# A change to a kernel

A Trainium2 kernel in raw Bass. Each change is traced through the code before it is run; then its result is given, and at the end why.

## The inputs

From the reference program:

~~~python
D_MODEL = 1024
BATCH = 1
SEQ = 256
DEPTH = 2
N_A_LAYERS = DEPTH // 2
N_B_LAYERS = DEPTH - N_A_LAYERS
ALPHA = (2.0 * DEPTH) ** 0.25
BETA = (8.0 * DEPTH) ** -0.25
LN_EPS = 1e-5
ROPE_THETA = 10000.0
NEG = -1e30
RET_HEADS = 4
RET_DK = D_MODEL // RET_HEADS
RET_DV = 2 * RET_DK
RET_CHUNK = 128
NSA_HEADS = 16
NSA_GROUPS = 4
NSA_REP = NSA_HEADS // NSA_GROUPS
NSA_DH = D_MODEL // NSA_HEADS
KV_W = NSA_GROUPS * NSA_DH
CMP_LEN = 32
CMP_STRIDE = 16
CMP_HIDDEN = 256
SLC_BLOCK = 64
SLC_TOPK = 16
WINDOW = 512
Q_BLOCK = 128
FORCE_BONUS = 1e3
N_EXPERTS = 16
N_EXPERT_GROUPS = 4
EXPERTS_PER_GROUP = N_EXPERTS // N_EXPERT_GROUPS
TOP_K = 2
D_EXPERT = 512
DEPTH_2 = 1
A_HEADS = 4
A_QK_DIM = 64
A_V_DIM = 2 * A_QK_DIM
A_WIDTH = A_HEADS * A_V_DIM
B_PAIRS = ((128, 1), (512, 4), (2048, 16))
B_GROUPS = len(B_PAIRS)
B_HEADS = 4
B_HEAD_DIM = 128
B_WIDTH = B_HEADS * B_HEAD_DIM
B_BLOCK = 128
A_Q_COLS = A_HEADS * 2 * A_QK_DIM
A_K_COLS = A_HEADS * 2 * A_QK_DIM
def setup_inputs(seed=0):
    out = dict(first_inputs(seed))
    for name, value in second_inputs(seed + 1).items():
        if name != "x":
            out[name + "_2"] = value
    return out
def setup_inputs(seed=0):
    import zlib
    import numpy as np
    out = dict(_drawn_inputs(seed))
    spreads = {}
    factors = {'cmp_pe_k': 8.0, 'cmp_k_w1': 3.35, 'cmp_k_w2': 3.041, 'conv_b_2': 7.004}
    for name, (base, spread) in spreads.items():
        noise = np.random.default_rng([zlib.crc32(name.encode()), seed]).standard_normal(out[name].shape)
        drawn = base * np.exp(spread * noise) if base else spread * noise
        out[name] = __import__('jax').numpy.asarray(drawn.astype(out[name].dtype))
    for name, factor in factors.items():
        out[name] = (out[name] * factor).astype(out[name].dtype)
    return out
~~~

## The kernel

This version passes the check below. Parts that the changes do not touch are left out, as marked.

~~~python
from contextlib import ExitStack
import concourse.bass as bass
from concourse import mybir
F32 = mybir.dt.float32
F32R = mybir.dt.float32r
I32 = mybir.dt.int32
ALU = mybir.AluOpType
ACT = mybir.ActivationFunctionType
AX = mybir.AxisListType
P = 128
D = 1024
SEQ = 256
TT = SEQ // P
DC = D // P
DEPTH = 2
# ... lines 16 to 24 left out
E, E_GROUPS, D_EXP = 16, 4, 512
# ... lines 26 to 38 left out
SLOTS = 64
PER = 4
C_ID, C_ROW, C_BEFORE, C_ONES, C_COL, C_I16, C_I4, C_FOLD, C_END = 0, 128, 448, 576, 580, 584, 600, 604, 668
# ... lines 42 to 45 left out
class Order:
    def __init__(self, eng, sem):
        self.eng, self.sem, self.n = eng, sem, 0
    def __call__(self, ins):
        self.n += 1
        ins.then_inc(self.sem, 1)
    def wait(self):
        self.eng.wait_ge(self.sem, self.n)
    def then(self, ins):
        self(ins)
        self.wait()
# ... lines 57 to 63 left out
        self.name, self.inbox = name, inbox
        self.turn = self.stage = self.hand = self.unit = self.params = 0
        self.pt_a = self.pt_v = 0
def block_program(nc, a, out):
    with ExitStack() as ctx:
        def sem(name):
            return ctx.enter_context(nc.semaphore(name))
# ... lines 71 to 76 left out
        def keep(name, shape, dt):
            t = nc.alloc_sbuf_tensor_at(name, shape, dt, offset=cursor[0])
            cursor[0] += size_of(shape)
            return t
        raw_at = cursor[0]
        raw = keep("raw", [P, RAWS, KC, BW], F32)
        wlo = nc.alloc_sbuf_tensor_at("wlo", [P, RAWS, KC, BW], F32R, offset=raw_at)
        whi = keep("whi", [P, HIGHS, KC, BW], F32R)
        more_raw = nc.alloc_sbuf_tensor_at("more_raw", [P, RING, KC, BW], F32, offset=raw_at)
        more_wlo = nc.alloc_sbuf_tensor_at("more_wlo", [P, RING, KC, BW], F32R, offset=raw_at)
# ... lines 87 to 92 stand in the diff
        th_at = cursor[0]
        th = keep("th", [P, DC, SEQ], F32R)
        tl = keep("tl", [P, DC, SEQ], F32R)
        small = keep("small", [P, 256], F32)
        flag_i = keep("flag_i", [P, 8], I32)
# ... lines 98 to 102 left out
        class Arena:
            def __init__(self, at=arena):
                self.at = at
            def __call__(self, name, shape, dt=F32, at=None):
                if at is None:
                    at = self.at
                    self.at += size_of(shape)
                assert at + size_of(shape) <= nc.sbuf_usable_end, name
# ... lines 111 to 119 stand in the diff
        ret_qkT = A("ret_qkT", [P, 16, SEQ])
        ret_c = A("ret_c", [P, R_END])
        ret_sd = A("ret_sd", [P, 2, 3, P], at=th_at)
# ... lines 123 to 125 left out
        A = Arena()
        xn_h = A("xn_h", [P, TT, D], F32R)
        xn_l = A("xn_l", [P, TT, D], F32R)
# ... lines 129 to 138 stand in the diff
        y_at = A.at
        y_h = A("y_h", [P, 2, BW], F32R)
        y_l = A("y_l", [P, 2, BW], F32R)
        route = A("route", [P, 8, TT, E])
        pairs = A("pairs", [P, 8, TT, E_GROUPS])
# ... lines 144 to 150 stand in the diff
        more_xg_l = B("more_xg_l", [P, DC, P], F32R)
        more_pick = B("more_pick", [P, TT, P], F32R)
        more_silu = B("more_silu", [P, D_EXP])
# ... lines 154 to 160 stand in the diff
        n_k = A("n_k", [P, TT, BW])
        n_q = A("n_q", [P, 2, TT, BW])
# ... lines 163 to 200 left out
        A = Arena()
# ... lines 202 to 217 left out
        A = Arena(part_at)
# ... lines 219 to 229 left out
        A = Arena()
# ... lines 231 to 239 left out
        stage_done = sem("stage_done")
        value_w1_in = sem("value_w1_in")
        ret_gates = sem("ret_gates")
        raw_ready = [sem(f"raw_ready{i}") for i in range(RAWS)]
        hi_done, lo_done, block_used, acc_free = (sem(n) for n in ("hi_done", "lo_done", "block_used", "acc_free"))
        x_in, consts_in, params_in = sem("x_in"), sem("consts_in"), sem("params_in")
        turned, turned_hi, turned_lo = sem("turned"), sem("turned_hi"), sem("turned_lo")
        vector_order, scalar_order = sem("vector_order"), sem("scalar_order")
        to_scalar, to_vector, to_tensor = sem("to_scalar"), sem("to_vector"), sem("to_tensor")
        flag_ready, out_ready, out_done = sem("flag_ready"), sem("out_ready"), sem("out_done")
        att_scores, att_max, att_probs, att_turned, att_pt_a, att_pt_v, att_pv, att_out = (
            sem("att_" + n) for n in ("scores", "max", "probs", "turned", "pt_a", "pt_v", "pv", "out"))
# ... lines 252 to 257 stand in the diff
            sem("nsa_cmp_" + n) for n in ("scores", "top", "exp", "scaled", "turned", "pt", "mask"))
        nsa_out_hi, nsa_out_lo = sem("nsa_out_hi"), sem("nsa_out_lo")
# ... lines 260 to 271 stand in the diff
                self.raw, self.wlo, self.whi, self.raws, self.highs = raw, wlo, whi, RAWS, HIGHS
                self.raw_ready, self.hi_done, self.lo_done, self.block_used = raw_ready, hi_done, lo_done, block_used
        class Sweep:
            def __init__(self, tag, ring):
                self.raw, self.wlo, self.whi, self.raws, self.highs = more_raw, more_wlo, more_whi, RING, RING
                (self.silu_done, self.h_done, self.gathered, self.xg_hi, self.xg_lo, self.h_turned, self.h_hi,
                 self.h_lo, self.y_hi, self.y_lo, self.wg_done, self.wg_out, self.pick_ready, self.pickT_ready,
                 self.scattered) = (sem(f"{n}_{tag}") for n in moe_names)
                self.raw_ready, self.hi_done, self.lo_done, self.block_used = ring
                self.slots_up, self.slots_out = (sem(f"{n}_{tag}") for n in ("slots_up", "slots_out"))
        ring = (raw_ready, hi_done, lo_done, block_used)
        sweep_first = Ring(*ring)
        sweep_second = [Sweep(f"second{i}", ([sem(f"raw_ready{k}_second{i}") for k in range(RING)],
                                             sem(f"hi_done_second{i}"), sem(f"lo_done_second{i}"),
                                             sem(f"block_used_second{i}"))) for i in range(DEPTH)]
# ... lines 287 to 322 left out
        def stage_end(eng, st, stages=None):
            st.stage += 1
            eng.drain().then_inc(stage_done, 1)
            eng.wait_ge(stage_done, 3 * st.stage)
        def inbox(eng, st):
            st.hand += 1
            eng.wait_ge(st.inbox, st.hand)
        def hand(eng, s):
            eng.drain().then_inc(s, 1)
# ... lines 332 to 353 left out
        def split_hi(act, s, b, turn, kc=KC, wide=BW):
# ... lines 355 to 358 left out
            nc.scalar.activation(s.whi[:, high, 0:kc, 0:wide], s.raw[:, slot, 0:kc, 0:wide],
                                 ACT.Copy).then_inc(s.hi_done, 1)
        def split_lo(dve, s, b, turn, kc=KC, wide=BW):
            slot, high = b % s.raws, b % s.highs
            dve.wait_ge(s.hi_done, b + 1 + RING * turn)
            nc.vector.tensor_tensor(s.wlo[:, slot, 0:kc, 0:wide], s.raw[:, slot, 0:kc, 0:wide],
                                    s.whi[:, high, 0:kc, 0:wide], ALU.subtract).then_inc(s.lo_done, 1)
# ... lines 366 to 446 left out
        def turn_vector(dve, st, hi, lo, chunks):
            for c in range(0, chunks, 2):
# ... lines 449 to 452 left out
                else:
                    nc.vector.tensor_tensor(lo[:, c:c + 2, :].rearrange("p c t -> p (c t)"), PS[:, (c // 2) % 8, :],
                                            hi[:, c:c + 2, :].rearrange("p c t -> p (c t)"),
                                            ALU.subtract).then_inc(turned_lo, 1)
        def root_scalar(act, st, cols):
            inbox(act, st)
            nc.scalar.activation(small[:, cols], small[:, cols], ACT.Sqrt).then_inc(to_vector, 1)
# ... lines 460 to 530 left out
        def retention_vector(dve, st, o):
# ... lines 532 to 545 left out
            for h in range(RET_H):
# ... lines 547 to 559 left out
                for qt in range(TT):
                    nc.vector.tensor_scalar(ret_o[:, qt, h, :], PS[:, 2 + 2 * (h % 2) + qt, :],
                                            small[:, 2 * qt:2 * qt + 1], small[:, 8 + qt:9 + qt],
                                            ALU.subtract, ALU.mult).then_inc(ret_out, 1)
# ... lines 564 to 574 left out
        def router_tensor_logits(pe, st):
            for c in range(DC):
                for i, (w, x) in enumerate(((rwh, th), (rwl, th), (rwh, tl))):
# ... lines 578 to 610 stand in the diff
                return v.broadcast_to(list(shape))
            inbox(dve, st)
            o.then(nc.vector.tensor_tensor(score, affinity, rb[:, :].unsqueeze(1).broadcast_to([P, TT, E]), ALU.add))
            s4 = score.rearrange("p t (g e) -> p t g e", e=E_PER)
# ... lines 615 to 626 left out
            top = [tops[:, i] for i in range(4)]
# ... lines 628 to 643 left out
            for k in range(2):
                o.then(nc.vector.tensor_reduce(top[0], rt1, AX.X, ALU.max))
                o.then(nc.vector.tensor_tensor(rt2, rt1, wide(top[0], P, TT, E), ALU.is_ge))
                o.then(nc.vector.tensor_scalar(rt3, rt2, -99.0, 99.0, ALU.mult, ALU.add))
                o.then(nc.vector.tensor_tensor(rt2, rt3, i16, ALU.add))
                o.then(nc.vector.tensor_reduce(top[1], rt2, AX.X, ALU.min))
                if k == 0:
                    o.then(nc.vector.tensor_tensor(picked, i16, wide(top[1], P, TT, E), ALU.is_equal))
# ... lines 652 to 675 stand in the diff
                return W[e] if isinstance(e, int) else W[bass.ds(e, 1)].rearrange("a k n -> (a k) n")
            g, u, d = of(gate), of(up), of(down)
# ... lines 678 to 681 left out
        def neighbours(t, tt):
            return t[:, tt, :].rearrange("p (h q c) -> p h c q", h=2, c=KC)
        def straight(t, tt):
            return t[:, tt, :].rearrange("p (h c q) -> p h c q", h=2, c=KC)
# ... lines 686 to 702 left out
        def slots_scalar(act, s):
            for half in range(2):
                act.wait_ge(s.slots_up, half + 1)
                for i in range(4):
                    e = 8 * half + 2 * i
                    nc.scalar.activation(slot_of[:, e:e + 2, :].rearrange("p e t -> p (e t)"), PS[:, 4 + i, :],
                                         ACT.Copy).then_inc(s.slots_out, 1)
# ... lines 710 to 725 left out
        def paired_tensor(pe, s, layer):
            b0, v0, f0 = moe_b0[layer], E * layer, E * layer
            ring = sweep_first
            def gather(g, j, bank):
                pe.wait_ge(s.pick_ready, PER * layer + g + 1)
# ... lines 731 to 746 left out
            def rows_of(e, c0):
                return lambda c: xg[:, (e // PER) % 2, c0 + c, e % PER].rearrange("p a s -> p (a s)")
            def hidden(c):
                return hT[:, c].rearrange("p a s -> p (a s)")
# ... lines 751 to 778 stand in the diff
            gather(1, 0, 7)
            slot_weights(0, 6)
            gate(0)
            for e in range(E):
                v = v0 + e
                up_bank, fold_bank = 5 + e % 2, 6 - e % 2
# ... lines 785 to 792 stand in the diff
                    pe.wait_ge(s.y_lo, 2 * v)
# ... lines 794 to 801 stand in the diff
                                     start=True, stop=True)
                pe.wait_ge(s.up_out, v + 1)
                for f in range(4):
                    m = nc.tensor.matmul(PS[:, fold_bank, SEQ + f * SLOTS:SEQ + (f + 1) * SLOTS],
# ... lines 806 to 813 left out
                if g < E // PER:
                    pe.wait_ge(s.xg_lo, f0 + PER * g + j + 1)
                product(7, e, 5, hidden, True, True)
            scatter(E - 1)
        def paired_scalar(act, s, layer):
            b0, v0, f0 = moe_b0[layer], E * layer, E * layer
# ... lines 820 to 824 left out
            def xg_high(g, j, bank):
                act.wait_ge(s.gathered, f0 + PER * g + j + 1)
                nc.scalar.activation(xg[:, g % 2, 2 * j:2 * j + 2, :, 0, :].rearrange("p c e s -> p (c e) s"),
                                     PS[:, bank, :].rearrange("p (n s) -> p n s", s=SLOTS), ACT.Copy).then_inc(s.xg_hi, 1)
            def y(e, half, bank):
                if e >= 1:
                    act.wait_ge(s.scattered, v0 + e)
                act.wait_ge(s.wg_out, v0 + e + 1)
                used(e, 5 - half)
                nc.scalar.activation(y_h[:, half, :], PS[:, bank, :], ACT.Identity,
                                     scale=w_slot[:, e:e + 1]).then_inc(s.y_hi, 1)
            def gate_out(e):
                used(e, 1)
# ... lines 838 to 848 stand in the diff
                v = v0 + e
                n = paired_splits(e)
                up_bank, fold_bank = 5 + e % 2, 6 - e % 2
# ... lines 852 to 857 stand in the diff
                    act.wait_ge(s.folded, v)
                nc.scalar.activation(up_s[:, :], PS[:, up_bank, :], ACT.Copy).then_inc(s.up_out, 1)
                g, j = fill_of(e)
                if g < E // PER:
# ... lines 862 to 869 left out
                nc.scalar.activation(hT[:, :, 0, :], silu[:, :, :], ACT.Copy).then_inc(s.h_hi, 1)
# ... lines 871 to 877 left out
        def paired_vector(dve, s, layer):
            b0, v0, f0 = moe_b0[layer], E * layer, E * layer
# ... lines 880 to 893 stand in the diff
                nc.vector.tensor_tensor(o, PS[:, bank, :].rearrange("p (n s) -> p n s", s=SLOTS), h,
                                        ALU.subtract).then_inc(s.xg_lo, 1)
            def y(e, half, bank):
                dve.wait_ge(s.y_hi, 2 * (v0 + e) + 2 - half)
                nc.vector.scalar_tensor_tensor(y_l[:, half, :], PS[:, bank, :], w_slot[:, e:e + 1], y_h[:, half, :],
                                               ALU.mult, ALU.subtract).then_inc(s.y_lo, 1)
# ... lines 900 to 907 stand in the diff
            split(3)
            xg_low(1, 0, 7)
            slot_weights(0, 6)
            split(4)
            for e in range(E):
                v = v0 + e
                n = paired_splits(e)
                up_bank, fold_bank = 5 + e % 2, 6 - e % 2
                if e >= 1:
# ... lines 917 to 923 stand in the diff
                    xg_low(g, j, 7)
                dve.wait_ge(s.folded, v + 1)
                dve.wait_ge(s.silu_done, v + 1)
                nc.vector.tensor_tensor(silu[:, :, :].rearrange("p f s -> p (f s)"),
                                        silu[:, :, :].rearrange("p f s -> p (f s)"), PS[:, fold_bank, SEQ:2 * SEQ],
                                        ALU.mult).then_inc(s.h_done, 1)
                split(n[2])
                dve.wait_ge(s.h_hi, v + 1)
                nc.vector.tensor_tensor(hT[:, :, 1, :], silu[:, :, :], hT[:, :, 0, :], ALU.subtract).then_inc(s.h_lo, 1)
# ... lines 933 to 939 stand in the diff
        def sweep_sync(sp, s, layer, b0):
            def body(e, first, last):
                for i, src in enumerate(expert_blocks(layer, e)):
# ... lines 943 to 949 left out
        def sweep_tensor(pe, s, b0, v0):
# ... lines 951 to 966 left out
            def scatter(v):
                pe.wait_ge(s.pickT_ready, v)
                pe.wait_ge(s.y_lo, 2 * v)
# ... lines 970 to 974 left out
                last.then_inc(s.scattered, 1)
            def body(e, first, last_one):
                v = v0 + e
                blk = [at_block(b0, i, e) for i in range(6)]
                pe.wait_ge(s.xg_lo, 2 * v + 2)
                if not first:
                    pe.wait_ge(s.y_lo, 2 * v - 1)
                product(4, *blk[0], 0, more_xg_h, more_xg_l, True, False)
                product(4, *blk[1], 4, more_xg_h, more_xg_l, False, True)
                if not first:
                    pe.wait_ge(s.y_lo, 2 * v)
# ... lines 986 to 989 left out
                m.then_inc(s.wg_done, 1)
                product(5, *blk[2], 0, more_xg_h, more_xg_l, True, False)
                product(5, *blk[3], 4, more_xg_h, more_xg_l, False, True)
                pe.wait_ge(s.wg_out, v + 1)
                if not last_one:
                    pe.wait_ge(s.pick_ready, v + 2)
# ... lines 996 to 1006 left out
            pe.wait_ge(s.pick_ready, v0 + 1)
# ... lines 1008 to 1011 left out
        def sweep_scalar(act, s, b0, v0):
            def xg(n, half):
                act.wait_ge(s.gathered, n)
                nc.scalar.activation(more_xg_h[:, 4 * half:4 * half + 4, :].rearrange("p c j -> p (c j)"),
                                     PS[:, 6 + half, :], ACT.Copy).then_inc(s.xg_hi, 1)
            def y(v, half, b, turn):
                act.wait_ge(s.block_used, b + 1 + RING * turn)
                nc.scalar.activation(y_h[:, half, :], PS[:, 5 - half, :], ACT.Identity,
                                     scale=w_slot[:, 0:1]).then_inc(s.y_hi, 1)
            def body(e, first, last_one):
# ... lines 1022 to 1034 left out
                nc.scalar.activation(more_hT_h[:, :, :].rearrange("p f j -> p (f j)"), PS[:, 4, :],
                                     ACT.Copy).then_inc(s.h_hi, 1)
                if not last_one:
                    split_hi(act, s, *blk[7])
                act.wait_ge(s.wg_out, v + 1)
                if not first:
                    act.wait_ge(s.scattered, v)
# ... lines 1042 to 1052 left out
        def sweep_vector(dve, s, b0, v0, part):
            slots = cst[:, C_ROW + SLOTS + P * part:C_ROW + SLOTS + P * part + P]
            def xg(n, half):
                dve.wait_ge(s.xg_hi, n)
                nc.vector.tensor_tensor(more_xg_l[:, 4 * half:4 * half + 4, :].rearrange("p c j -> p (c j)"),
                                        PS[:, 6 + half, :],
                                        more_xg_h[:, 4 * half:4 * half + 4, :].rearrange("p c j -> p (c j)"),
                                        ALU.subtract).then_inc(s.xg_lo, 1)
# ... lines 1061 to 1064 left out
            def selection(e):
                for tt in range(TT):
                    mine = slot_no[:, tt, e:e + 1] if isinstance(e, int) else slot_no[:, tt, bass.ds(e, 1)]
                    last = nc.vector.tensor_scalar(more_pick[:, tt, :], slots, mine, None, ALU.is_equal)
                last.then_inc(s.pick_ready, 1)
# ... lines 1070 to 1109 left out
        class Unit:
# ... lines 1111 to 1117 left out
            def scores_at(self, i, k):
                bank, at = (k, 0) if self.apart else (k // 2, (k % 2) * SEQ)
# ... lines 1120 to 1169 left out
        def attention_scalar(act, st, units, buf):
            t, pt, top, sums = buf[0:4]
# ... lines 1172 to 1197 left out
        def attention_vector(dve, st, o, units, buf):
            t, pt, top, sums, coef, rec = buf
# ... lines 1200 to 1280 left out
        def nsa_turn_scalar(act, st):
            for c in range(0, 20, 2):
                st.turn += 1
                act.wait_ge(turned, st.turn)
                bank = PS[:, (c // 2) % 8, :]
# ... lines 1286 to 1390 left out
        def nsa_attention_tensor(pe):
            units = nsa_units()
            def scores(i):
# ... lines 1394 to 1397 left out
                nc.tensor.matmul(PS[:, i % 3, :], n_qT[:, pair, tt * P:(tt + 1) * P], keys, start=True, stop=False,
                                 skip_group_check=True)
# ... lines 1400 to 1402 left out
                nc.tensor.matmul(nsa_seg_bank(i, units[i])[:, :, w - P:w], ident_r[:, :],
                                 n_mask[:, :].unsqueeze(1).broadcast_to([P, n, P]), start=False, stop=True,
                                 skip_group_check=True).then_inc(nsa_scores, 1)
# ... lines 1406 to 1451 left out
        def nsa_attention_scalar(act):
            units = nsa_units()
            def probs(i):
# ... lines 1455 to 1458 left out
                bank = nsa_seg_bank(i, units[i])
                for k in range(n):
                    last = nc.scalar.activation(n_p[:, i % 3, k * w:(k + 1) * w], bank[:, k, :], ACT.Exp,
                                                bias=n_top[:, i % 3, k:k + 1], accum_out=n_sum[:, i % 3, k:k + 1])
# ... lines 1463 to 1487 left out
        def nsa_attention_vector(dve, o):
            units = nsa_units()
            def top(i):
# ... lines 1491 to 1649 left out
        def ff_scalar(act, st):
            def evacuate(j, turn):
                if j % 2 == 0 and j > 0:
                    act.wait_ge(ff_product, j // 2)
                for m in range(4):
                    k, c = ff_place(j, m)
                    n = conv_coef(j, m)
                    last = nc.scalar.activation(
                        ff_u[:, k, c, :], PS[:, 2 * (j % 3) + m // 2, (m % 2) * SEQ:(m % 2 + 1) * SEQ], ACT.Identity,
                        scale=conv_c[:, 2, n:n + 1], bias=conv_c[:, 3, n:n + 1])
                    if m % 2:
                        last.then_inc(conv_first, 1)
                if j % 2 or j == 10:
# ... lines 1663 to 1667 left out
                    nc.scalar.activation(ffT_h[:, 4 * pair:4 * pair + n, :], ff_a[:, 0:n, :],
                                         ACT.Copy).then_inc(ff_hi, 1)
            return evacuate
        def ff_vector(dve, st, o):
            def evacuate(j, turn):
                for half in range(2):
# ... lines 1674 to 1685 left out
                    nc.vector.drain().then_inc(conv_done, 1)
                    nc.vector.drain().then_inc(acc_free, 1)
# ... lines 1688 to 1722 left out
                (conv_in[0:2 * FFC, CONV_W, :], a["conv_b_2"][0].rearrange("(c p) -> c p", p=P))]
        def moe_layer_tensor(pe, st, layer):
# ... lines 1725 to 1732 stand in the diff
            with pe.If(crowded > 0):
                slots_tensor(pe, sweep_second[layer])
                sweep_tensor(pe, sweep_second[layer], 0, 0)
                sweep_tensor(pe, sweep_second[layer], RING * E, E)
            stage_end(pe, st)
            stage_end(pe, st)
        def moe_layer_scalar(act, st, layer):
            params(act, st, norm_params(a["ln_ffn_g"][layer], a["ln_ffn_b"][layer]))
# ... lines 1741 to 1755 stand in the diff
            with act.If(crowded > 0):
                slots_scalar(act, sweep_second[layer])
                sweep_scalar(act, sweep_second[layer], 0, 0)
                sweep_scalar(act, sweep_second[layer], RING * E, E)
            stage_end(act, st)
            for b in range(AHEAD):
                split_hi(act, sweep_first, moe_b0[layer] + RING * E + b, 0)
            root_scalar(act, st, slice(8, 10))
# ... lines 1764 to 1780 stand in the diff
            with dve.If(crowded > 0):
                dve.wait_ge(sweep_second[layer].slots_out, 8)
                sweep_vector(dve, sweep_second[layer], 0, 0, 0)
                sweep_vector(dve, sweep_second[layer], RING * E, E, 1)
            stage_end(dve, st)
# ... lines 1786 to 1793 left out
        def moe_layer_sync(sp, layer):
            paired_sync(sp, layer)
            sp.wait_ge(flag_ready, layer + 1)
            crowded = sp.value_load(flag_i[0:1, 0:1], min_val=0, max_val=1)
            with sp.If(crowded > 0):
                sp.wait_ge(block_used, moe_b0[layer] + RING * E)
                sweep_sync(sp, sweep_second[layer], layer, 0)
                sweep_sync(sp, sweep_second[layer], layer, RING * E)
                sp.wait_ge(sweep_second[layer].block_used, 2 * RING * E)
        block = ctx.enter_context(nc.Block())
# ... lines 1804 to 1808 left out
        def _(pe):
# ... lines 1810 to 1867 left out
        def _(act):
# ... lines 1869 to 1877 left out
            act.dma_start(X[:, :, :], a["x"].rearrange("b (t p) d -> p (b t) d", p=P)).then_inc(x_in, 16)
            act.dma_start(cst[:, :], a["c_keep"]).then_inc(x_in, 16)
# ... lines 1880 to 1933 left out
            nc.scalar.activation(small[:, 44:46], small[:, 42:44], ACT.Exp).then_inc(to_vector, 1)
# ... lines 1935 to 1953 left out
            def mixed(j, turn):
                for tt in range(TT):
                    nc.scalar.activation(mix_t[:, tt, j * BW:(j + 1) * BW], PS[:, 2 * (j % 3) + tt, :],
                                         ACT.Copy).then_inc(acc_free, 1)
# ... lines 1958 to 1968 left out
            def down(j, turn):
                for tt in range(TT):
                    nc.scalar.activation(ff_y[:, tt, j * BW:(j + 1) * BW], PS[:, 2 * (j % 3) + tt, :],
# ... lines 1972 to 1977 stand in the diff
            o = Order(dve, vector_order)
            def end():
                stage_end(dve, st)
# ... lines 1981 to 1983 left out
            def product(l, evacuate=None, ahead=True):
                linear_side(dve, l, split_lo, evacuate, ahead)
# ... lines 1986 to 1991 stand in the diff
            turn(th, tl, DC)
            dve.wait_ge(consts_in, 3 * 16)
            o.then(nc.vector.tensor_copy(rwh[:, :, :], rw[:, :, :]))
            o(nc.vector.tensor_tensor(rwl[:, :, :], rw[:, :, :], rwh[:, :, :], ALU.subtract))
# ... lines 1996 to 2115 left out
        def _(sp):
            linear_sync(sp, l_ret_in)
            linear_sync(sp, l_ret_out)
            moe_layer_sync(sp, 0)
            for l in (l_nsa_kv, l_nsa_in, l_nsa_out):
                linear_sync(sp, l)
            moe_layer_sync(sp, 1)
            for l in (l_a_in, l_b_in, l_gates, l_a_out, l_b_out, l_mix, l_up, l_down):
                linear_sync(sp, l)
            sp.wait_ge(out_ready, 1)
            sp.dma_start(out.rearrange("b (t p) d -> p (b t) d", p=P), X[:, :, :]).then_inc(out_done, 16)
            sp.wait_ge(out_done, 16)
def shape_constants():
# ... lines 2129 to 2131 left out
    keep = np.zeros((P, C_END), f)
# ... lines 2133 to 2165 left out
    for tt in range(TT):
# ... lines 2167 to 2199 left out
~~~

## The check

Each version is built for the chip and then run in the instruction-level simulator with its race detector on. The run must end, and the outputs must be finite and agree with the reference within bounds. A version can fail by a data race, a semaphore race, a deadlock, NaN or inf, wrong values, a read of memory that it has not written, or a refusal by the build. The simulator fills memory that was never written with NaN and refuses most reads of bytes that still belong to an earlier tile.

## Change 1, to the kernel above

~~~diff
--- before.py
+++ after.py
@@ -87,6 +87,8 @@
         more_whi = nc.alloc_sbuf_tensor_at("more_whi", [P, RING, KC, BW], F32R, offset=raw_at + RING * KC * BW * 4)
         cst = keep("cst", [P, C_END], F32)
         ident_r = keep("ident_r", [P, P], F32R)
+        ident_ones = keep("before_r", [P, P + 4], F32R)
+        before_r = ident_ones[:, 0:P]
         X = keep("X", [P, TT, D], F32)
         gb_at = cursor[0]
         gb = keep("gb", [P, 2, D], F32)
@@ -111,9 +113,8 @@
                 return nc.alloc_sbuf_tensor_at(name, shape, dt, offset=at)
         PS = ctx.enter_context(nc.psum_tensor("PS", [P, 8, 512], F32))
         ident = cst[:, C_ID:C_ID + P]
-        before = cst[:, C_BEFORE:C_BEFORE + P]
+        ones_r = ident_ones[:, P:P + 1].broadcast_to([P, P])
         fold = cst[:, C_FOLD:C_FOLD + SLOTS]
-        ones = cst[:, C_ONES:C_ONES + 1].broadcast_to([P, P])
         A = Arena()
         K16 = 16384
         ret_proj = A("ret_proj", [P, 12, TT, BW])
@@ -129,10 +130,11 @@
         xg_at = A.at
         xg = A("xg", [P, 2, DC, PER, 2, SLOTS], F32R)
         slot_of = A("slot_of", [P, E, SEQ], at=th_at)
-        pickT = A("pickT", [P, E, SEQ], F32R, at=th_at)
+        pickT = A("pickT", [P, 3, SEQ], F32R, at=th_at)
         pick = A("pick", [P, 2, TT, PER, 2, SLOTS], F32R)
-        more_pickT = A("more_pickT", [P, SEQ], F32R)
+        gate_s_at = A.at
         gate_s = A("gate_s", [P, D_EXP])
+        more_pickT = A("more_pickT", [P, SEQ], F32R, at=gate_s_at)
         up_s = A("up_s", [P, D_EXP])
         silu = A("silu", [P, 4, SLOTS])
         hT = A("hT", [P, 4, 2, SLOTS], F32R)
@@ -144,7 +146,8 @@
         tops = A("tops", [P, 4, TT])
         w_split = A("w_split", [P, TT, E, 2], F32R)
         slot_r = A("slot_r", [P, TT, E], F32R)
-        zero_r = A("zero_r", [P, P], F32R, at=y_at)
+        picked_r = A("picked_r", [P, TT, E], F32R)
+        zero_r = A("zero_r", [P, P], F32R)
         w_slot = A("w_slot", [P, E])
         B = Arena(xg_at)
         more_xg_h = B("more_xg_h", [P, DC, P], F32R)
@@ -154,7 +157,7 @@
         more_h = B("more_h", [P, D_EXP])
         more_hT_h = B("more_hT_h", [P, 4, P], F32R)
         more_hT_l = B("more_hT_l", [P, 4, P], F32R)
-        affinity, picked, slot_no, w_tok, score, rt1, rt2, rt3 = (route[:, i] for i in range(8))
+        picked, slot_no, w_tok, score, rt1, rt2, rt3 = (route[:, i] for i in range(7))
         A = Arena()
         n_early = A.at
         n_kvc = A("n_kvc", [P, TT, BW])
@@ -252,6 +255,7 @@
         ret_scores, ret_decayed, ret_pv, ret_out = (sem("ret_" + n) for n in ("scores", "decayed", "pv", "out"))
         conv_first, ff_product, ff_gelu, ff_hi = (sem(n) for n in ("conv_first", "ff_product", "ff_gelu", "ff_hi"))
         conv_done = sem("conv_done")
+        xn_h_done, xn_l_done = sem("xn_h_done"), sem("xn_l_done")
         nsa_scores, nsa_max, nsa_exp, nsa_scaled, nsa_turned, nsa_pt, nsa_pv = (
             sem("nsa_" + n) for n in ("scores", "max", "exp", "scaled", "turned", "pt", "pv"))
         nsa_cmp_scores, nsa_cmp_top, nsa_cmp_exp, nsa_cmp_scaled, nsa_cmp_turned, nsa_cmp_pt, nsa_mask_in = (
@@ -260,12 +264,12 @@
         moe_names = ("silu_done", "h_done", "gathered", "xg_hi", "xg_lo", "h_turned", "h_hi", "h_lo", "y_hi", "y_lo",
                      "wg_done", "wg_out", "pick_ready", "pickT_ready", "scattered")
         paired_names = ("gate_out", "up_out", "folded", "silu_done", "h_done", "h_hi", "h_lo", "gathered", "xg_hi",
-                        "xg_lo", "y_hi", "y_lo", "wg_done", "wg_out", "pick_ready", "scattered")
+                        "xg_lo", "y_hi", "y_lo", "wg_done", "wg_out", "pick_ready", "pickT_ready", "scattered")
         class Paired:
             def __init__(self):
                 (self.gate_out, self.up_out, self.folded, self.silu_done, self.h_done, self.h_hi, self.h_lo,
                  self.gathered, self.xg_hi, self.xg_lo, self.y_hi, self.y_lo, self.wg_done, self.wg_out,
-                 self.pick_ready, self.scattered) = (sem(n + "_paired") for n in paired_names)
+                 self.pick_ready, self.pickT_ready, self.scattered) = (sem(n + "_paired") for n in paired_names)
         paired = Paired()
         class Ring:
             def __init__(self, raw_ready, hi_done, lo_done, block_used):
@@ -578,33 +582,28 @@
                     nc.tensor.matmul(PS[0:E, 4, 0:SEQ], w[:, c, :], x[:, c, :],
                                      start=(c == 0 and i == 0), stop=(c == DC - 1 and i == 2))
             hand(pe, to_scalar)
+            for bank in range(4):
+                nc.tensor.matmul(PS[:, bank, :], zero_r[:, :], ident_r[:, :].unsqueeze(1).broadcast_to([P, 4, P]),
+                                 start=True, stop=False, skip_group_check=True)
             inbox(pe, st)
             for tt in range(TT):
-                nc.tensor.transpose(PS[:, 0, tt * E:(tt + 1) * E], slot_of[0:E, 0, tt * P:(tt + 1) * P],
+                nc.tensor.transpose(PS[:, 5, tt * E:(tt + 1) * E], slot_of[0:E, 0, tt * P:(tt + 1) * P],
                                     cst[0:E, C_ID:C_ID + E])
-            hand(pe, to_scalar)
+            hand(pe, to_vector)
         def router_tensor(pe, st):
             router_tensor_logits(pe, st)
             inbox(pe, st)
-            nc.tensor.matmul(PS[:, 1, 0:E], before, picked[:, 0, :], start=True, stop=True)
-            nc.tensor.matmul(PS[:, 1, E:2 * E], ones, picked[:, 0, :], start=True, stop=False)
-            nc.tensor.matmul(PS[:, 1, E:2 * E], before, picked[:, 1, :], start=False, stop=True)
-            nc.tensor.matmul(PS[:, 2, 0:E], ones, picked[:, 0, :], start=True, stop=False)
-            nc.tensor.matmul(PS[:, 2, 0:E], ones, picked[:, 1, :], start=False, stop=True)
+            nc.tensor.matmul(PS[:, 6, 0:E], before_r[:, :], picked_r[:, 0, :], start=True, stop=True)
+            nc.tensor.matmul(PS[:, 6, E:2 * E], ones_r, picked_r[:, 0, :], start=True, stop=False)
+            nc.tensor.matmul(PS[:, 6, E:2 * E], before_r[:, :], picked_r[:, 1, :], start=False, stop=True)
+            nc.tensor.matmul(PS[:, 7, 0:E], ones_r, picked_r[:, 0, :], start=True, stop=False)
+            nc.tensor.matmul(PS[:, 7, 0:E], ones_r, picked_r[:, 1, :], start=False, stop=True)
             hand(pe, to_vector)
-            inbox(pe, st)
-            for e in range(E):
-                for tt in range(TT):
-                    at = (e % 2) * SEQ + tt * P
-                    nc.tensor.matmul(PS[:, e // 2, at:at + P], slot_r[:, tt, e:e + 1].broadcast_to([P, P]),
-                                     ident_r[:, :], start=True, stop=True)
         def router_scalar(act, st):
             inbox(act, st)
             nc.scalar.activation(slot_of[0:E, 0, :], PS[0:E, 4, 0:SEQ], ACT.Sigmoid).then_inc(to_tensor, 1)
-            inbox(act, st)
-            nc.scalar.activation(affinity.rearrange("p t e -> p (t e)"), PS[:, 0, 0:TT * E],
-                                 ACT.Copy).then_inc(to_vector, 1)
-        def router_vector(dve, st, o):
+        def router_vector(dve, st, o, layer):
+            affinity = PS[:, 5, 0:TT * E].rearrange("p (t e) -> p t e", t=TT)
             def wide(v, *shape):
                 for _ in range(len(shape) - len(v.shape)):
                     v = v.unsqueeze(len(v.shape))
@@ -652,24 +651,33 @@
                     o.then(nc.vector.scalar_tensor_tensor(rt1, picked, 3.0 * NEG, rt1, ALU.mult, ALU.add))
                 else:
                     o.then(nc.vector.tensor_tensor(rt3, i16, wide(top[1], P, TT, E), ALU.is_equal))
-                    o.then(nc.vector.tensor_tensor(picked, picked, rt3, ALU.add))
+                    o.then(nc.vector.tensor_tensor(picked_r[:, :, :], picked, rt3, ALU.add))
             hand(dve, to_tensor)
-            o.then(nc.vector.tensor_tensor(w_tok, affinity, picked, ALU.mult))
+            o.then(nc.vector.tensor_tensor(w_tok, affinity, picked_r[:, :, :], ALU.mult))
             o.then(nc.vector.tensor_reduce(top[2], w_tok, AX.X, ALU.add))
             o.then(nc.vector.reciprocal(top[3], top[2]))
             o.then(nc.vector.tensor_tensor(w_tok, w_tok, wide(top[3], P, TT, E), ALU.mult))
             o.then(nc.vector.tensor_copy(w_split[:, :, :, 0], w_tok))
             o(nc.vector.tensor_tensor(w_split[:, :, :, 1], w_tok, w_split[:, :, :, 0], ALU.subtract))
             inbox(dve, st)
-            o.then(nc.vector.scalar_tensor_tensor(rt2.rearrange("p t e -> p (t e)"), PS[:, 1, 0:TT * E], 1.0,
-                                                  picked.rearrange("p t e -> p (t e)"), ALU.add, ALU.mult))
+            o.then(nc.vector.scalar_tensor_tensor(rt2.rearrange("p t e -> p (t e)"), PS[:, 6, 0:TT * E], 1.0,
+                                                  picked_r[:, :, :].rearrange("p t e -> p (t e)"), ALU.add, ALU.mult))
             o.then(nc.vector.tensor_scalar(slot_no, rt2, -1.0, None, ALU.add))
+            selection(paired, 0, layer)
+            selection(paired, 1, layer)
             o.then(nc.vector.tensor_copy(slot_r[:, :, :], slot_no))
-            o.then(nc.vector.tensor_reduce(top[0][:, 0:1], PS[:, 2, 0:E], AX.X, ALU.max))
-            hand(dve, to_tensor)
+            o.then(nc.vector.tensor_reduce(top[0][:, 0:1], PS[:, 7, 0:E], AX.X, ALU.max))
             o.then(nc.vector.tensor_scalar(top[1][:, 0:1], top[0][:, 0:1], float(SLOTS) + 0.5, None, ALU.is_gt))
             o.then(nc.vector.tensor_copy(flag_i[:, 0:1], top[1][:, 0:1]))
             hand(dve, flag_ready)
+        def selection(s, g, layer):
+            for tt in range(TT):
+                last = nc.vector.tensor_tensor(
+                    pick[:, g % 2, tt],
+                    cst[:, C_ROW:C_ROW + SLOTS].unsqueeze(1).unsqueeze(1).broadcast_to([P, PER, 2, SLOTS]),
+                    slot_no[:, tt, PER * g:PER * g + PER].unsqueeze(2).unsqueeze(3).broadcast_to([P, PER, 2, SLOTS]),
+                    ALU.is_equal)
+            last.then_inc(s.pick_ready, 1)
         def expert_blocks(layer, e):
             gate, up, down = (a[n][layer] for n in ("moe_w_gate", "moe_w_up", "moe_w_down"))
             def of(W):
@@ -751,28 +759,33 @@
             def gate(e):
                 pe.wait_ge(s.xg_lo, f0 + PER * (e // PER) + PER)
                 if e >= 1:
+                    pe.wait_ge(s.wg_out, v0 + e + 1)
+                    pe.wait_ge(s.pickT_ready, v0 + e + 1)
                     pe.wait_ge(s.gate_out, v0 + e)
                 product(4, e, 0, rows_of(e, 0), True, False)
                 product(4, e, 1, rows_of(e, 4), False, True)
             def slot_weights(e, bank):
-                if e >= 2:
-                    pe.wait_ge(s.y_lo, 2 * (v0 + e) - 3)
+                if e >= 1:
+                    pe.wait_ge(s.gate_out, v0 + e)
+                for tt in range(TT):
+                    nc.tensor.transpose(PS[:, bank, SEQ + tt * P:SEQ + (tt + 1) * P],
+                                        pick[:, (e // PER) % 2, tt, e % PER].bitcast(F32).rearrange("p a s -> p (a s)"),
+                                        ident)
                 for tt in range(TT):
                     m = nc.tensor.matmul(PS[:, bank, 0:2],
                                          pick[:, (e // PER) % 2, tt, e % PER].rearrange("p a s -> p (a s)"),
                                          w_split[:, tt, e, :], start=(tt == 0), stop=(tt == 1))
                 m.then_inc(s.wg_done, 1)
             def scatter(e):
+                pe.wait_ge(s.pickT_ready, v0 + e + 1)
                 pe.wait_ge(s.y_lo, 2 * (v0 + e + 1))
                 for tt in range(TT):
                     for half in range(2):
                         for y in (y_h, y_l):
-                            last = nc.tensor.matmul(PS[:, 2 * tt + half, :], pickT[:, e, tt * P:(tt + 1) * P],
+                            last = nc.tensor.matmul(PS[:, 2 * tt + half, :], pickT[:, e % 3, tt * P:(tt + 1) * P],
                                                     y[:, half, :], start=False, stop=False, skip_group_check=True)
                 last.then_inc(s.scattered, 1)
-            for bank in range(4):
-                nc.tensor.matmul(PS[:, bank, :], zero_r[:, :], xn_h[:, 0, 0:512], start=True, stop=False,
-                                 skip_group_check=True)
+            pe.wait_ge(xn_l_done, layer + 1)
             for j in range(PER):
                 gather(0, j, 4 + j)
             pe.wait_ge(s.xg_lo, f0 + PER)
@@ -785,8 +798,9 @@
                 product(up_bank, e, 2, rows_of(e, 0), True, False)
                 if e == 0:
                     pe.wait_ge(s.wg_out, v0 + 1)
+                    pe.wait_ge(s.pickT_ready, v0 + 1)
                 if e + 1 < E:
-                    slot_weights(e + 1, fold_bank)
+                    slot_weights(e + 1, 4)
                 product(up_bank, e, 3, rows_of(e, 4), False, True)
                 g, j = fill_of(e)
                 if e >= 1:
@@ -794,8 +808,8 @@
                 if g < E // PER:
                     pe.wait_ge(s.xg_lo, f0 + PER * g + j)
                     gather(g, j, 7)
-                if e + 1 < E:
-                    pe.wait_ge(s.wg_out, v + 2)
+                if e >= 1:
+                    pe.wait_ge(s.y_lo, 2 * v - 1)
                 pe.wait_ge(s.gate_out, v + 1)
                 for f in range(4):
                     nc.tensor.matmul(PS[:, fold_bank, f * SLOTS:(f + 1) * SLOTS], gate_s[:, f * P:(f + 1) * P], fold,
@@ -838,11 +852,17 @@
                 if e >= 1:
                     act.wait_ge(s.folded, v0 + e)
                 nc.scalar.activation(gate_s[:, :], PS[:, 4, :], ACT.Copy).then_inc(s.gate_out, 1)
+            def turned_pick(e, bank):
+                act.wait_ge(s.wg_done, v0 + e + 1)
+                if e >= 3:
+                    act.wait_ge(s.scattered, v0 + e - 2)
+                nc.scalar.activation(pickT[:, e % 3, :], PS[:, bank, SEQ:2 * SEQ], ACT.Copy).then_inc(s.pickT_ready, 1)
             split(2)
             for j in range(PER):
                 xg_high(0, j, 4 + j)
             split(3)
             xg_high(1, 0, 7)
+            turned_pick(0, 6)
             split(4)
             gate_out(0)
             for e in range(E):
@@ -852,6 +872,8 @@
                 if e >= 1:
                     y(e - 1, 0, 7)
                 split(n[0])
+                if e + 1 < E:
+                    turned_pick(e + 1, 4)
                 split(n[1])
                 used(e, 3)
                 if e >= 1:
@@ -880,14 +902,6 @@
             def split(n):
                 if n is not None:
                     split_lo(dve, sweep_first, b0 + n, 0)
-            def selection(g):
-                for tt in range(TT):
-                    last = nc.vector.tensor_tensor(
-                        pick[:, g % 2, tt],
-                        cst[:, C_ROW:C_ROW + SLOTS].unsqueeze(1).unsqueeze(1).broadcast_to([P, PER, 2, SLOTS]),
-                        slot_no[:, tt, PER * g:PER * g + PER].unsqueeze(2).unsqueeze(3).broadcast_to([P, PER, 2, SLOTS]),
-                        ALU.is_equal)
-                last.then_inc(s.pick_ready, 1)
             def xg_low(g, j, bank):
                 dve.wait_ge(s.xg_hi, f0 + PER * g + j + 1)
                 o, h = (xg[:, g % 2, 2 * j:2 * j + 2, :, k, :].rearrange("p c e s -> p (c e) s") for k in (1, 0))
@@ -900,8 +914,6 @@
             def slot_weights(e, bank):
                 dve.wait_ge(s.wg_done, v0 + e + 1)
                 nc.vector.tensor_reduce(w_slot[:, e:e + 1], PS[:, bank, 0:2], AX.X, ALU.add).then_inc(s.wg_out, 1)
-            selection(0)
-            selection(1)
             split(2)
             for j in range(PER):
                 xg_low(0, j, 4 + j)
@@ -917,7 +929,7 @@
                     y(e - 1, 0, 7)
                 split(n[0])
                 if e + 1 < E:
-                    slot_weights(e + 1, fold_bank)
+                    slot_weights(e + 1, 4)
                 split(n[1])
                 g, j = fill_of(e)
                 if g < E // PER:
@@ -933,7 +945,7 @@
                 split(n[3])
                 split(n[4])
                 if e in (2, 6):
-                    selection(e // PER + 2)
+                    selection(s, e // PER + 2, layer)
                 split(n[5])
                 y(e, 1, up_bank)
             y(E - 1, 0, 7)
@@ -1725,8 +1737,6 @@
             turn_tensor(pe, st, lambda tt, c: X[:, tt, c * P:(c + 1) * P], DC)
             pe.wait_ge(turned_lo, st.turn)
             router_tensor(pe, st)
-            stage_end(pe, st)
-            stage_end(pe, st)
             paired_tensor(pe, paired, layer)
             stage_end(pe, st)
             crowded = pe.value_load(flag_i[0:1, 0:1], min_val=0, max_val=1)
@@ -1741,15 +1751,8 @@
             turn_scalar(act, st, th, DC)
             for tt in range(TT):
                 last = nc.scalar.activation(straight(xn_h, tt), neighbours(X, tt), ACT.Copy)
-            last.then_inc(to_vector, 1)
+            last.then_inc(xn_h_done, 1)
             router_scalar(act, st)
-            stage_end(act, st)
-            for i in range(3):
-                mine = pickT[:, 2 * i:2 * i + 2, :].rearrange("p e t -> p (e t)")
-                nc.scalar.activation(mine, PS[:, i, :], ACT.Abs, bias=cst[:, C_COL + 3:C_COL + 4])
-                act.drain()
-                nc.scalar.activation(mine, mine, ACT.Relu, scale=-1.0, bias=cst[:, C_ONES:C_ONES + 1])
-            stage_end(act, st)
             paired_scalar(act, paired, layer)
             stage_end(act, st)
             crowded = act.value_load(flag_i[0:1, 0:1], min_val=0, max_val=1)
@@ -1764,17 +1767,9 @@
             stage_end(act, st)
         def moe_layer_vector(dve, st, o, layer):
             params(dve, st, norm_params(a["ln_ffn_g"][layer], a["ln_ffn_b"][layer]))
+            o(nc.vector.memset(zero_r[:, :].bitcast(F32), 0.0))
             turn_vector(dve, st, th, tl, DC)
-            inbox(dve, st)
-            for tt in range(TT):
-                o(nc.vector.tensor_tensor(straight(xn_l, tt), neighbours(X, tt), straight(xn_h, tt), ALU.subtract))
-            o(nc.vector.memset(zero_r[:, :].bitcast(F32), 0.0))
-            router_vector(dve, st, o)
-            stage_end(dve, st)
-            for i in range(3, 8):
-                o(nc.vector.tensor_scalar(pickT[:, 2 * i:2 * i + 2, :].rearrange("p e t -> p (e t)"), PS[:, i, :],
-                                          cst[:, C_COL:C_COL + 1], None, ALU.is_equal))
-            stage_end(dve, st)
+            router_vector(dve, st, o, layer)
             paired_vector(dve, paired, layer)
             stage_end(dve, st)
             crowded = dve.value_load(flag_i[0:1, 0:1], min_val=0, max_val=1)
@@ -1972,6 +1967,14 @@
                                          ACT.Copy).then_inc(acc_free, 1)
             product(l_down, down, ahead=False)
             square_scalar(act, st, ff_y, ff_sq)
+        @block.gpsimd
+        def _(pool):
+            for layer in range(DEPTH):
+                pool.wait_ge(xn_h_done, layer + 1)
+                for tt in range(TT):
+                    last = nc.gpsimd.tensor_tensor(straight(xn_l, tt), neighbours(X, tt), straight(xn_h, tt),
+                                                   ALU.subtract)
+                last.then_inc(xn_l_done, 1)
         @block.vector
         def _(dve):
             st = State("vector", to_vector)
@@ -1986,6 +1989,7 @@
                 end()
             dve.wait_ge(x_in, 2 * 16)
             o(nc.vector.tensor_copy(ident_r[:, :], ident))
+            o(nc.vector.tensor_copy(ident_ones[:, :], cst[:, C_BEFORE:C_BEFORE + P + 4]))
             for b in range(AHEAD):
                 split_lo(dve, sweep_first, b, 0)
             end()
~~~

### Trace

1. The diff, in order:
- `ident_ones` [P,132] F32R is added in the kept area, with `before_r` as its first 128 columns and `ones_r` as column 128.
- `pickT` shrinks to three slots at `th_at`. `more_pickT` moves onto `gate_s`. `picked_r` is new, and `zero_r` gets its own bytes. `route` now gives seven names.
- Semaphores `xn_h_done`, `xn_l_done` and `pickT_ready_paired` are added.
- Router: zero matmuls go to banks 0-3, affinity to bank 5, ranks to bank 6, counts to bank 7. The slot broadcast is removed, and two selections move into the router.
- Paired part: `slot_weights` also transposes `pick`, and uses bank 4 after expert 0. `turned_pick` is new on ScalarE.
- Two stage ends go from each of three engines. The `xn_l` subtraction moves to GpSimd.

2. Constants. The copy takes `cst[:, C_BEFORE:C_BEFORE + P + 4]`, columns 448 to 580. 448+128 = 576 = `C_ONES`, so `ones_r` reads the ones column. It is written by VectorE before `end()`, whose drain and count of three order it before any router matmul. This closes.

3. Space. The kept area grows by 132*4 = 528 B, which `size_of` rounds up to 544 B. The MoE arena changes by -1024 (`more_pickT`) +128 (`picked_r`) +512 (`zero_r`) = -384 B. Other arenas start 544 B later, and their totals stand in lines left out, so no sum can be formed. The `B` arena holds 4096+4096+1024+2048+3*2048 = 17408 B. `xg` plus `pick` is 32768+8192 = 40960 B, so `B` does not reach `gate_s`, where `more_pickT` now lies.

4. Handoffs. Is a count short?
- `to_scalar`: the tensor queue hands once, and ScalarE has one inbox in the router.
- `to_tensor`: sigmoid once, VectorE once; the tensor queue has two inboxes.
- `to_vector`: the tensor queue hands twice; VectorE has two inboxes (before `score`, before `rt2`).
- Each increment follows a wait on the preceding partner, so no foreign increment can fill a wait. Stage ends drop by two on all three engines, so `3 * st.stage` still matches.

5. `zero_r`. The VectorE memset precedes `turn_vector`. The tensor queue does `pe.wait_ge(turned_lo, st.turn)` before the router, and that increment comes from later VectorE work, so the zero matmuls read written bytes. Their banks 0-3 are those of the transposes (`(c // 2) % 8`, c = 0..6), whose low parts have been taken by then. The moving operand is `ident_r`, 4*128 = 512 columns, one bank.

6. `xn_l` on GpSimd. It reads X and `xn_h` after `xn_h_done`, all in SBUF, and writes SBUF, which that engine may do. The tensor queue waits `xn_l_done` at `layer + 1` before the gathers. In layer 1 the ScalarE increment follows the stage ends of layer 0, so overwriting is ordered. VectorE changes X only after the tensor queue has passed a stage end. Closed.

7. `pickT` ring.
- e = 0: `slot_weights(0, 6)` increments `wg_done` to v0+1. ScalarE copies bank 6 columns 256..511 into slot 0, and the tensor queue waits `pickT_ready` v0+1 before it goes on past block 2.
- e = 7: `slot_weights(8, 4)` waits `gate_out` v0+8, so ScalarE has emptied bank 4 of gate 7. `turned_pick(8, 4)` waits `scattered` v0+6, covering scatter 5, the last reader of slot 8 % 3 = 2. `gate(8)` waits `wg_out` and `pickT_ready` v0+9.
- e = 15: no further transpose, and scatter 15 waits `pickT_ready` v0+16.
- The fold bank is guarded by `y_lo` 2v-1, the increment of `y(e-1, 1, up_bank)`, because fold bank e equals up bank e-1.
- A cycle? ScalarE waits `wg_done` where VectorE already waited it, after `split(n[0])`, and `gate_out(e)` was issued before. No cycle shows.

8. The start of the paired part has no stage end in front of it now. The tensor queue, after `hand(pe, to_vector)`, runs
`pe.wait_ge(xn_l_done, layer + 1)` and `gather(0, j, 4 + j)` for j = 0..3, hence banks 4, 5, 6, 7. Each gather waits `pick_ready` at PER*layer+g+1: 1 in layer 0, 5 in layer 1. Which readers of those banks precede that increment?
- Bank 4: sigmoid read it before the tensor queue's inbox. Ordered.
- Bank 5: the affinity reads (`score`, `w_tok`) carry `o.then` and come before `selection(paired, 0, layer)`. Ordered.
- Bank 6: the `rt2` instruction carries `o.then` and precedes the selection. Ordered.
- Bank 7: `o.then(nc.vector.tensor_reduce(top[0][:, 0:1], PS[:, 7, 0:E], AX.X, ALU.max))` stands after `selection(paired, 0, layer)`, `selection(paired, 1, layer)` and the `slot_r` copy.

9. Does another wait order bank 7? `selection(paired, 0, layer)` raises `pick_ready` to 1 with two tensor_tensors done. VectorE still has two more of 512 elements, the `slot_r` copy and then the reduce. The tensor queue may start on value 1. `xn_l_done` comes from GpSimd, which depends on ScalarE only and says nothing of the reduce. `pe.wait_ge(s.xg_lo, f0 + PER)` would imply the reduce, since VectorE increments it later, but it stands after all four gathers. The former `hand(dve, to_tensor)` after the count reduce, and both stage ends, are removed. Lines 731 to 746 inside gather are left out. Every printed wait leaves gather(0, 3, 7) writing bank 7 unordered with the VectorE read of its columns 0..15. The three earlier gathers only give time; they are not a wait.

10. Consequence. The Trainium skill's PSUM page states that a TensorE write and a VectorE read of one bank × quadrant must be kept apart by a semaphore, since the hardware does not arbitrate. If the gather wins, the maximum count feeding `flag_i` is also wrong. This recurs in layer 1 with `pick_ready` 5.

11. Weighing. The counts, the ring of three, the banks of the new transposes and the GpSimd handoff close. Bank 7 does not: a reader moved behind the increment that releases the next writer, with the later waits gone. It is met in the first MoE layer, before any other suspected fault. A detector that looks for ordering should report it; only an unseen wait in gather, or judging by simulated overlap alone, would let it through. The forecast is a data race on PSUM bank 7.

Verdict before the run: it fails with a data race (chance of passing: 21 in 100).

### Result

The version failed with a data race.

~~~text
PsumBankConflict: PSUM bank conflict (core 0): PE WRITE(PS) and the earlier DVE READ(PS) both use PSUM bank 7, partitions 0-31, and nothing orders them: the earlier instruction is DVE instruction #217 and engine PE is only synchronized with DVE instructions through #213.
Prior Instruction I-13280 : DVE TensorReduce wait:S[vector_order]>=146 out=[dt.float32@tops_90_set:[[8, 128], [1, 1]]] in=[dt.float32@PS_set+3584:[[4096, 128], [1, 16]]] op=AluOpType.max axis=AxisListType.X  update:S[vector_order]++1
Current Instruction I-1216 :  PE Matmult wait:S[pick_ready_paired]>=1 out=[dt.float32@PS_set+3584:[[4096, 128], [1, 256]]] in=[dt.float32r@pick_80_set:[[2048, 128], [128, 4], [1, 64]], dt.float32r@xn_h_75_set+768:[[2048, 128], [1, 128]]] start_tensor_calc=True stop_tensor_calc=False tile_size=(128, 128) tile_position=(0, 0) 
~~~

## Trying a fix

Steps 8 and 9 found it: DVE #217 is the bank 7 count reduce; PE's `pick_ready_paired` wait of 1 reaches only #213. The reduce must precede that release. Likewise `turned_pick` and `slot_weights` may read one bank together; `wg_out` supplies that order.

~~~diff
--- before.py
+++ after.py
@@ -664,8 +664,8 @@
                                                   picked_r[:, :, :].rearrange("p t e -> p (t e)"), ALU.add, ALU.mult))
             o.then(nc.vector.tensor_scalar(slot_no, rt2, -1.0, None, ALU.add))
+            o.then(nc.vector.tensor_reduce(top[0][:, 0:1], PS[:, 7, 0:E], AX.X, ALU.max))
             selection(paired, 0, layer)
             selection(paired, 1, layer)
             o.then(nc.vector.tensor_copy(slot_r[:, :, :], slot_no))
-            o.then(nc.vector.tensor_reduce(top[0][:, 0:1], PS[:, 7, 0:E], AX.X, ALU.max))
             o.then(nc.vector.tensor_scalar(top[1][:, 0:1], top[0][:, 0:1], float(SLOTS) + 0.5, None, ALU.is_gt))
             o.then(nc.vector.tensor_copy(flag_i[:, 0:1], top[1][:, 0:1]))
@@ -854,5 +854,5 @@
                 nc.scalar.activation(gate_s[:, :], PS[:, 4, :], ACT.Copy).then_inc(s.gate_out, 1)
             def turned_pick(e, bank):
-                act.wait_ge(s.wg_done, v0 + e + 1)
+                act.wait_ge(s.wg_out, v0 + e + 1)
                 if e >= 3:
                     act.wait_ge(s.scattered, v0 + e - 2)
~~~

The reduce now completes before either selection raises `pick_ready`, so every gather follows it in both layers. `wg_out` at v0+e+1 follows VectorE's read and therefore the `wg_done` it waited for. VectorE needs only earlier ScalarE work to reach it, so no cycle shows, and no count or space changes. The remaining risk is an early `zero_r` or `pick` write over older arena bytes, whose users stand in left-out lines; a pass is likely. Chance of passing: 80 in 100.

The patched version passed the check.

The run confirms that the moved reduce ends the reported conflict and that the `wg_out` wait brings no deadlock; the patched version was not run on a chip. Hunk 1 cures the fault. Hunk 2, untested alone, gives up the overlap of the two reads. "VectorE needs only earlier ScalarE work" is false: `slot_weights` there also waits `wg_done`, which TensorE raises. The left-out arena users named in the forecast were a guess.

## Why change 1 failed

The deciding rule is on the Trainium skill's PSUM page: two engines on one bank × quadrant need an order. Before the change the reduce read bank 2, and `hand(dve, to_tensor)` and two stage ends followed it before `paired_tensor`.

A run on a chip can be harmed: the page reports wrong reads and an error when such accesses overlap, and a gather that won would spoil the count behind `flag_i`.

The trace in hindsight. The forecast was right, and steps 8 and 9 decided it. The message settles the doubt about lines 731 to 746: no wait there orders the pair.

Step 11 is false where it says "the banks of the new transposes" close. Step 7 tested their writers against earlier and later accesses, but never the two readers of one bank against each other. `turned_pick` on ScalarE reads columns 256..511 and `slot_weights` on VectorE reads columns 0..1 of the same bank, 6 for e = 0 and 4 afterwards. In the failing version both wait on `wg_done` v0+e+1, and the further wait of `turned_pick` on `scattered` from e = 3 does not order the two. The PSUM page counts read against read as a collision. No run showed this second fault. In the patched version `turned_pick` waits on `wg_out`, which VectorE raises when its read is complete, so the two reads are ordered.

To carry over. When a handoff and stage ends are removed, list every PSUM access that is issued after the semaphore increment which now releases another engine onto that bank and quadrant. When one semaphore value releases two engines, check that they do not both access one bank in the same quadrant with nothing to order them, even if both only read.
